# A change to a kernel

A Trainium2 kernel in Tile. Each change is traced through the code before it is run; then its result is given, and at the end why.

## The inputs

From the reference program:

~~~python
D_MODEL = 1024
BATCH = 1
SEQ = 256
DEPTH = 1
D_MIX = D_MODEL
HEAD_DIM = 64
NSA_HEADS = 8
NSA_KV_HEADS = 2
NSA_WIDTH = NSA_HEADS * HEAD_DIM
KV_W = NSA_KV_HEADS * HEAD_DIM
CONV_GROUPS = 8
CONV_WIDTH = D_MIX - NSA_WIDTH
CONV_K = 3
CMP_BLK = 32
CMP_STRIDE = 16
SEL_BLK = 64
SEL_TOPN = 8
WINDOW = 512
Q_BLK = 64
FORCE_SCORE = 1e4
REL_BUCKETS = 32
REL_MAX_DIST = 128
PEER_HEADS = 8
PEER_NKEYS = 128
PEER_EXPERTS = PEER_NKEYS * PEER_NKEYS
PEER_QDIM = 128
PEER_TOPK = 16
PEER_CHUNK = 128
EPS = 1e-6
IN_SIZES = (NSA_WIDTH, KV_W, KV_W, KV_W, KV_W, KV_W, KV_W, NSA_HEADS * 3,
            CONV_WIDTH, CONV_WIDTH, CONV_WIDTH)
IN_COLS = sum(IN_SIZES)
SPLIT_POINTS = tuple(int(v) for v in np.cumsum(IN_SIZES)[:-1])
kernel_name = 'hybrid_nsa_shortconv_peer'
_drawn_inputs = setup_inputs
def setup_inputs(seed: int = 0) -> dict:
    key = jax.random.key(seed)
    ks = jax.random.split(key, 24)
    L, D, dh = DEPTH, D_MODEL, HEAD_DIM
    def nrm(k, shape, s):
        return jax.random.normal(k, shape, jnp.float32) * s
    def gain(k, shape):
        return 1.0 + 0.05 * jax.random.normal(k, shape, jnp.float32)
    return {
        'x': nrm(ks[0], (BATCH, SEQ, D), 1.0),
        'c': nrm(ks[1], (BATCH, D), 1.0),
        'ln_mix_g': gain(ks[2], (L, D)),
        'ln_ffn_g': gain(ks[3], (L, D)),
        'w_mod': nrm(ks[4], (L, D, 6 * D), 0.5 * D ** -0.5),
        'b_mod': nrm(ks[5], (L, 6 * D), 0.02),
        'w_in': nrm(ks[6], (L, D, IN_COLS), D ** -0.5),
        'cmp_pe_k': nrm(ks[7], (L, CMP_BLK, dh), 0.1),
        'cmp_pe_v': nrm(ks[8], (L, CMP_BLK, dh), 0.1),
        'cmp_wk1': nrm(ks[9], (L, CMP_BLK * dh, dh), (CMP_BLK * dh) ** -0.5),
        'cmp_wk2': nrm(ks[10], (L, dh, dh), dh ** -0.5),
        'cmp_wv1': nrm(ks[11], (L, CMP_BLK * dh, dh), (CMP_BLK * dh) ** -0.5),
        'cmp_wv2': nrm(ks[12], (L, dh, dh), dh ** -0.5),
        'conv_w': nrm(ks[13], (L, CONV_K, 1, CONV_WIDTH), CONV_K ** -0.5),
        'norm_attn_g': gain(ks[14], (L, NSA_WIDTH)),
        'norm_conv_g': gain(ks[15], (L, CONV_WIDTH)),
        'w_out': nrm(ks[16], (L, D_MIX, D), D_MIX ** -0.5),
        'peer_wq': nrm(ks[17], (L, D, PEER_HEADS * PEER_QDIM), D ** -0.5),
        'peer_keys': nrm(ks[18], (L, PEER_HEADS, 2, PEER_NKEYS, PEER_QDIM // 2), (PEER_QDIM // 2) ** -0.5),
        'peer_u': nrm(ks[19], (L, PEER_EXPERTS, D), D ** -0.5),
        'peer_v': nrm(ks[20], (L, PEER_EXPERTS, D), PEER_HEADS ** -0.5),
        'rel_table': nrm(ks[21], (REL_BUCKETS, NSA_HEADS), 0.5),
        'ln_final_g': gain(ks[22], (D,)),
    }
def setup_inputs(seed=0):
    import zlib
    import numpy as np
    out = dict(_drawn_inputs(seed))
    spreads = {}
    factors = {'ln_ffn_g': 4.015,
     'cmp_pe_k': 8.0,
     'cmp_pe_v': 3.886,
     'norm_attn_g': 4.927,
     'norm_conv_g': 4.572}
    for name, (base, spread) in spreads.items():
        noise = np.random.default_rng([zlib.crc32(name.encode()), seed]).standard_normal(out[name].shape)
        drawn = base * np.exp(spread * noise) if base else spread * noise
        out[name] = __import__('jax').numpy.asarray(drawn.astype(out[name].dtype))
    for name, factor in factors.items():
        out[name] = (out[name] * factor).astype(out[name].dtype)
    return out
~~~

## The kernel

This version passes the check below. Parts that the changes do not touch are left out, as marked.

~~~python
import math
from contextlib import ExitStack
from itertools import chain, zip_longest
import numpy as np
import concourse.bass as bass
import concourse.tile as tile
from concourse import mybir
from concourse.masks import make_identity
F32 = mybir.dt.float32
F32R = mybir.dt.float32r
F16 = mybir.dt.float16
I32 = mybir.dt.int32
U32 = mybir.dt.uint32
AF = mybir.ActivationFunctionType
OP = mybir.AluOpType
AX = mybir.AxisListType.X
PSUM = bass.MemoryType.PSUM
DRAM = bass.MemoryType.DRAM
T = 256
D = 1024
KT_ = 8
H = 8
NE = 128
XA = 74
EPS = 1e-6
NEG = -1e30
FREE = 1.3
GSC = 2.0 ** 15
(V_C, V_G1, V_G2, V_SH1, V_SC1, V_SH2, V_SC2) = range(0, 56, 8)
V_GA, V_GC, V_CW = 56, 60, 64
NVEC = 76
def layer(nc, tc, d, dbg=None):
    V, S, G, E, Q = nc.vector, nc.scalar, nc.gpsimd, nc.tensor, nc.sync
    es = ExitStack()
    def pool(name, bufs=1, space=None, stack=es, side=None):
        kw = {"space": space} if space is not None else {}
        if side:
            kw["side"] = side
        return stack.enter_context(tc.tile_pool(name=name, bufs=bufs, **kw))
    def show(name, ap):
        if dbg and name in dbg:
# ... lines 42 to 47 stand in the diff
    def weights(src, n=D):
        raw = wst.tile([128, n], F32, name="wraw", bufs=4)
        Q.dma_start(raw, src)
        return raw
    def split(raw, name="w", p=wst, bufs=3):
        n = raw.shape[1]
        hi = p.tile([128, n], F32R, name=name + "hi", tag=name + "hi", bufs=bufs)
        lo = p.tile([128, n], F32R, name=name + "lo", bufs=bufs)
        if act_busy[0]:
            act_busy[0] -= 1
            V.tensor_copy(hi, raw)
        else:
            S.copy(hi, raw)
        V.tensor_sub(lo, raw, hi.bitcast(F32))
        return hi, lo
    win, wv = d["win"], d["wv"]
# ... lines 64 to 69 stand in the diff
    act_busy = [0]
    def ahead(n=3):
        while order and len(ready) < n:
            src, w = order.pop(0)
            ready.append(split(weights(src, w)))
    def next_weights():
        ahead()
        return ready.pop(0)
    hs = ExitStack()
    hp_ = pool("hT", stack=hs, side="right")
    fs = ExitStack()
    f = pool("front", stack=fs)
    aw = pool("awork", stack=fs)
# ... lines 83 to 88 stand in the diff
    oneh = f.tile([33, 384], F32, name="oneh")
    S.dma_start(oneh, d["oneh"])
    S.preload_act_table_set("natural_log_exp_and_others")
    ones = const.tile([128, 128], F32, name="ones")
    V.memset(ones, 1.0)
    ident = const.tile([128, 128], F32, name="ident")
    make_identity(nc, ident)
    def rstd_steps(out, sums, n, name, rest=None, p=None):
        w = sums.shape[1]
        t = (p or aw).tile([128, 4, w], F32, name=name, bufs=1)
        V.tensor_scalar(t[:, 0], sums, 1.0 / n, EPS if rest is None else rest, op0=OP.mult, op1=OP.add)
        S.activation(t[:, 1], t[:, 0], AF.Ln)
        S.activation(t[:, 2], t[:, 1], AF.Exp, scale=-0.5)
        yield
        if w == 1:
            V.scalar_tensor_tensor(t[:, 3], t[:, 2], t[:, 0], t[:, 2], op0=OP.mult, op1=OP.mult)
# ... lines 105 to 107 left out
        yield
        V.tensor_scalar(t[:, 3], t[:, 3], -0.5, 1.5, op0=OP.mult, op1=OP.add)
        yield
        V.tensor_mul(out, t[:, 2], t[:, 3])
        yield
    def rstd(*args):
        for _ in rstd_steps(*args):
            pass
    cact = const.tile([128, KT_], F32, name="cact")
    ct = f.tile([128, KT_], F32, name="ct")
    S.activation(ct, vec[:, V_C:V_C + 8], AF.Exp, scale=-1.0)
    V.tensor_scalar(ct, ct, 1.0, None, op0=OP.add)
    V.reciprocal(ct, ct)
# ... lines 121 to 141 stand in the diff
        for n in range(2):
            p = psp.tile([128, 512], F32, name=tag, bufs=2)
            mm(p, ones, acc[:, n * 512:(n + 1) * 512], True, True)
# ... lines 145 to 229 stand in the diff
        return p
    KT = f.tile([128, 528], F32, name="KT")
    vc = f.tile([64, 64], F32, name="vc")
    cw1 = [f.tile([128, 16, 64], F32, name="cw1%d" % s, tag="wohi", bufs=4) for s in range(2)]
    cw2 = f.tile([64, 2, 64], F32, name="cw2")
    Ys = []
    for s in range(2):
        Y = f.tile([128, 4, 144], F32, name="Y%d" % s)
        G.memset(Y, 0.0)
        p = project()
        Q.dma_start(Y[:, 2, 0:16], d["pe"][:, s])
        pv = p.rearrange("p (t a) -> p a t", a=2)
        for g in range(2):
            for a in range(2):
                S.copy(Y[a * 64:(a + 1) * 64, g, 0:128], pv[g * 64:(g + 1) * 64, a])
        Ys.append(Y)
        if s == 0:
            for i in range(2):
                Q.dma_start(cw1[i], d["cw1"][:, i])
            Q.dma_start(cw2, d["cw2"])
    def compress(s):
        hp = ps.tile([64, 4, 2, 16], F32, name="pt", bufs=1)
# ... lines 252 to 257 stand in the diff
        V.tensor_scalar(t[:, 0], z[:, 0:2, 0], z[:, 2, 0, 0:1], None, op0=OP.add)
# ... lines 259 to 272 stand in the diff
                mm(p[g * 64:(g + 1) * 64, 0:16], cw2[:, 0], hid[:, g, 0:16], True, True)
            S.copy(KT[:, 0:16], p[:, 0:16])
# ... lines 275 to 301 stand in the diff
                wh, wl = (w[:, kk * 280:(kk + 1) * 280] for w in (whi, wlo))
                mm(pv[a], hh, wh, k + kk == 0, False)
# ... lines 304 to 311 stand in the diff
    G.iota(rowi, pattern=[[0, 1]], base=0, channel_multiplier=1, allow_small_or_imprecise_dtypes=True)
    V.tensor_scalar(rowi, rowi, 31.0, None, op0=OP.is_ge)
    V.tensor_scalar(gate[:, 0, 0:24:3], gate[:, 0, 0:24:3], rowi, None, op0=OP.mult)
    mc = [f.tile([128, 4, T], F32R, name="mchi"), f.tile([128, 4, T], F32R, name="mclo")]
    sums = [f.tile([128, T], F32, name="sumc"), f.tile([128, T], F32, name="suma")]
    def square(i, c, src):
        if c == 0:
            S.activation(sums[i], src, AF.Square)
        else:
# ... lines 321 to 347 stand in the diff
            mm(p[:, a:a + 1], sums[i][:, a * 128:(a + 1) * 128], ones[:, 0:1], True, True)
# ... lines 349 to 481 stand in the diff
    i2T = gp.tile([128, T], F16, name="i2T")
    gT = [gp.tile([128, T], F16, name="gThi"), gp.tile([128, T], F16, name="gTlo")]
    iot = gp.tile([128, 128, 4], F16, name="iot")
    Ba = pool("Ba").tile([128, T // 4, XA, 4], F32, name="Ba")
    ps = pool("psg", space=PSUM)
    tk = ExitStack()
    k = pool("topk", stack=tk)
    kps = pool("pstk", space=PSUM, stack=tk)
    iof = k.tile([128, 128, 4], F32, name="iof")
    G.iota(iof, pattern=[[1, 128], [0, 4]], base=0, channel_multiplier=0, allow_small_or_imprecise_dtypes=True)
    V.tensor_copy(iot, iof)
# ... lines 493 to 499 stand in the diff
            p = [kps.tile([128, 2, 128], F32, name="pk", bufs=2) for s in range(2)]
            for a in range(2):
                for s in range(2):
                    half = slice(s * 64, (s + 1) * 64)
                    mm(p[s][:, a], q[half, a * 128:(a + 1) * 128], pk[half, h], True, True)
            for s in range(2):
                S.copy(sco[:, :, h, s], p[s])
        q = None
        for h in range(H):
            whi, wlo = next_weights()
            p = kps.tile([128, T], F32, name="pq", bufs=2)
            for kk in range(KT_):
                prod3(p, whi, wlo, kk, kk, kk == 0, kk == KT_ - 1)
# ... lines 513 to 515 left out
            S.copy(q, p)
            yield
        yield
        score(q, H - 1)
    def topk():
        v = k.tile([128, 16, 2, 16], F32, name="tv")
        ix = k.tile([128, 16, 2, 16], U32, name="tix")
        lo8, hi8 = slice(0, 8), slice(8, 16)
# ... lines 524 to 583 left out
        for th in range(16):
# ... lines 585 to 588 left out
            yield 1.10
            V.tensor_reduce(eid[:, th], e, axis=AX, op=OP.add)
            yield 1.80
# ... lines 592 to 594 left out
        for a in range(2):
            ts = slice(a * 128, (a + 1) * 128)
            p = kps.tile([128, 2, 128], F32, name="pk", bufs=2)
            E.transpose(p[:, 0], eid[:, a * 8:(a + 1) * 8].rearrange("p h j -> p (h j)"), ident)
            E.transpose(p[:, 1], w[:, a * 8:(a + 1) * 8].rearrange("p h j -> p (h j)"), ident)
            V.tensor_copy(ei[:, 0, ts], p[:, 0])
            ws = k.tile([128, 128], F32, name="ws", bufs=2)
            V.tensor_scalar(ws, p[:, 1], GSC, None, op0=OP.mult)
            V.tensor_copy(gT[0][:, ts], ws)
            V.tensor_sub(gT[1][:, ts], ws, gT[0][:, ts])
# ... lines 605 to 608 left out
        yield 0.90
    def gelu_tile(B, j):
        whi, wlo = next_weights()
        p = ps.tile([128, T], F32, name="ps", bufs=2)
        for kk in range(KT_):
            prod3(p, whi, wlo, kk, kk, kk == 0, kk == KT_ - 1)
# ... lines 615 to 621 stand in the diff
        mod_rows(acc, bias, bias, kps, "pq")
        V.tensor_scalar(bias, bias, 1.0 / GSC, None, op0=OP.mult)
        G.dma_start(gt2d, bias)
        yield 0.6
    gt2d = dram.tile([128, D], F32, name="gt2d")
    steps, gates = topk(), last_gate()
    for h, _ in enumerate(queries()):
        if h == H:
            gelu_tile(Ba, 0)
        if h > 1:
            next(steps)
            next(steps)
            next(steps)
    show("sco", sco)
    free = 0.0
    for i in range(1, XA):
        gelu_tile(Ba, i)
        free += FREE
        if i % 6 == 5:
            free -= next(gates, 0.0)
        while free > 0:
            free -= next(steps, 1.0)
    for _ in chain(steps, gates):
        pass
# ... lines 646 to 649 left out
    acc = [[ops.tile([128, 512], F32, name="acc%d%d" % (a, n)) for n in range(2)] for a in range(2)]
# ... lines 651 to 653 left out
    class Gate:
        def __init__(self, B, e0, n):
            self.B, self.e0, self.n = B, e0, n
            self.tb, self.hot, self.sums = 0, None, None
        def onehots(self):
# ... lines 659 to 661 left out
            ts, n, e0 = slice(self.tb * 8, self.tb * 8 + 8), self.n, self.e0
# ... lines 663 to 700 left out
    def split_acts(i):
# ... lines 702 to 704 left out
        src = B[:, :, j:j + 2, :].rearrange("p b e t -> p e b t")
# ... lines 706 to 713 left out
    def out_tile(i, acts, w, a, ns=(0, 1)):
        (ah, al), (vh, vl) = acts, w
        ts = slice(a * 128, (a + 1) * 128)
# ... lines 717 to 719 left out
    gate = Gate(Ba, 0, XA)
# ... lines 721 to 732 left out
    gate = Gate(Bb, XA, NE - XA)
    gate.onehots()
    for i in range(0, NE - 2, 2):
        gate.multiply()
        later = split_acts(i + 2)
# ... lines 738 to 749 left out
        if i == XA - 4:
# ... lines 751 to 755 left out
            lnf = fin.tile([128, D], F32, name="lnf")
            Q.dma_start(x1, x1d)
            Q.dma_start(g2, gt2d)
            row_bias(2, lnf)
            S.preload_act_table_set("natural_log_exp_and_others")
    w = [next_weights() for _ in range(3)]
    last = list(zip((NE - 3, NE - 2, NE - 1), (acts, later, later), w))
    for tiles, a, n in ((last[:2], 0, 0), (last[:2], 0, 1), (last[2:], 0, 0), (last[2:], 0, 1), (last, 1, 0), (last, 1, 1)):
        for i, t, wt in tiles:
            out_tile(i, t, wt, a, (n,))
    ms = fin.tile([128, 2, 8], F32, name="ms")
    y = fin.tile([128, 2, D], F32, name="y")
    def residual(a, n, c0=0, c1=512):
        cs = slice(n * 512 + c0, n * 512 + c1)
        t = fin.tile([128, c1 - c0], F32, name="ft%d" % c0)
        V.tensor_mul(t, acc[a][n][:, c0:c1], g2[:, cs])
        yield
        V.tensor_add(x1[:, a, cs], x1[:, a, cs], t)
        yield
    def squares(a, i, c0, c1, out):
        S.activation(out[:, :c1 - c0], x1[:, a, c0:c1], AF.Square, accum_out=ms[:, a, i:i + 1])
    def gather(a, i):
        V.tensor_scalar(ms[:, a, 4 + i:5 + i], ms[:, a, i:i + 1], 1.0 / D, ms[:, a, 3 + i:4 + i] if i else EPS,
                        op0=OP.mult, op1=OP.add)
    def norm(a, i):
# ... lines 781 to 789 stand in the diff
    run(residual(0, 1))
    squares(0, 1, 512, 1024, acc[0][1])
    G.tensor_mul(y[:, 0, 512:], x1[:, 0, 512:], lnf[:, 512:])
    gather(0, 0)
    res, nrm = residual(1, 0), norm(0, 1)
    next(res)
    next(nrm)
    next(res)
    squares(1, 0, 0, 512, acc[0][0])
    G.tensor_mul(y[:, 1, :512], x1[:, 1, :512], lnf[:, :512])
    ra, rb = residual(1, 1, 0, 256), residual(1, 1, 256, 512)
    next(nrm)
    next(ra)
    next(nrm)
    next(rb)
    next(nrm)
    next(ra)
    squares(1, 1, 512, 768, acc[0][1])
    gather(1, 0)
    next(rb)
    squares(1, 2, 768, 1024, acc[0][0])
    r0, r1 = ms[:, 0, 7:8], ms[:, 1, 7:8]
    V.tensor_scalar(y[:, 0, :512], y[:, 0, :512], r0, None, op0=OP.mult)
    store(0, Q, 0, 512)
# ... lines 814 to 837 left out
def _layout(x, c, ln_mix_g, ln_ffn_g, w_mod, b_mod, w_in, cmp_pe_k, cmp_pe_v, cmp_wk1, cmp_wk2, cmp_wv1, cmp_wv2,
# ... lines 839 to 848 left out
    vec = np.concatenate([col(np.asarray(c)[0]), col(ln_mix_g[0]), col(ln_ffn_g[0]), col(bm[0]), col(bm[1]),
# ... lines 850 to 855 left out
    wo = np.asarray(w_out)[0]
    wo = np.concatenate([wo[:512][perm], wo[512:]], axis=0).reshape(8, 128, 1024)
# ... lines 858 to 879 left out
~~~

## The check

Each version is built for the chip and then run in the instruction-level simulator with its race detector on. The run must end, and the outputs must be finite and agree with the reference within bounds. A version can fail by a data race, a semaphore race, a deadlock, NaN or inf, wrong values, a read of memory that it has not written, or a refusal by the build. The simulator fills memory that was never written with NaN and refuses most reads of bytes that still belong to an earlier tile. Tile gives a tile its slot at its first write; tiles of one tag take their slots in the order in which the code first writes them, while other ready work may be reordered; a deadlock over slots is found when the kernel is built.

## Change 1, to the kernel above

~~~diff
--- before.py
+++ after.py
@@ -42,6 +42,7 @@
             Q.dma_start(dbg[name], ap)
     def mm(out, lhsT, rhs, start, stop):
         E.matmul(out, lhsT, rhs, start=start, stop=stop)
+    es.enter_context(tc.manual_schedule())
     const = pool("const")
     dram = pool("dram", space=DRAM)
     wst = pool("wst")
@@ -64,6 +65,7 @@
     order = [(win[i], D) for i in (4, 5, 0, 1, 2, 3, 6, 7)]
     order += [(wv[:, k * 280:(k + 2) * 280], 560) for k in range(0, KT_, 2)]
     order += [(win[i + c], D) for c in range(4) for i in (16, 12, 8)]
+    order += [(d["w_out"][k], D) for k in range(3)]
     order += [(d["wq"][h], D) for h in range(H)] + [(d["ut"][i], D) for i in range(NE)]
     order += [(d["v"][i], D) for i in range(NE)]
     ready = []
@@ -83,6 +85,9 @@
     ps = pool("psf", space=PSUM, stack=fs)
     vec = const.tile([128, NVEC], F32, name="vec")
     S.dma_start(vec, d["vec"])
+    xn = f.tile([128, 2, D], F32, name="x")
+    for a in range(2):
+        Q.dma_start(xn[:, a], d["x"][a * 128:(a + 1) * 128])
     rel = f.tile([33, H], F32, name="rel")
     V.memset(rel, NEG)
     S.dma_start(rel[:32], d["rel"])
@@ -121,21 +126,21 @@
     V.tensor_mul(cact, vec[:, V_C:V_C + 8], ct)
     def mod_tile(j, k):
         return d["w_mod"][k * 128:(k + 1) * 128, j * D:(j + 1) * D]
-    def mod_steps(j, acc, eng, load):
-        for k in range(KT_):
-            w = load(mod_tile(j, k))
-            if k == 0:
-                S.activation(acc, w, AF.Copy, scale=cact[:, 0:1])
-            elif eng is V:
-                V.scalar_tensor_tensor(acc, w, cact[:, k:k + 1], acc, op0=OP.mult, op1=OP.add)
-            else:
-                S.activation(w, w, AF.Copy, scale=cact[:, k:k + 1])
-                eng.tensor_add(acc, acc, w)
-            yield 1.2
-    def mod_cols(p, acc):
-        for k in range(KT_):
-            E.matmul(p[:, k:k + 1], acc[:, k * 128:(k + 1) * 128], ones[:, 0:1], start=k == 0,
-                     stop=k == KT_ - 1, skip_group_check=True)
+    def gather_mod(acc, w, k):
+        if k == 0:
+            V.tensor_scalar(acc, w, cact[:, 0:1], None, op0=OP.mult)
+        else:
+            V.scalar_tensor_tensor(acc, w, cact[:, k:k + 1], acc, op0=OP.mult, op1=OP.add)
+    def mod_cols(acc, k0, k1):
+        p = ps.tile([128, k1 - k0], F32, name="pj", bufs=2)
+        for k in range(k0, k1):
+            E.matmul(p[:, k - k0:k - k0 + 1], acc[:, k * 128:(k + 1) * 128], ones[:, 0:1], start=k == k0,
+                     stop=k == k1 - 1, skip_group_check=True)
+        return p
+    def mod_vec(j, acc, vb):
+        o = const.tile([128, KT_], F32, name="mod%d" % j)
+        V.tensor_add(o, mod_cols(acc, 0, KT_), vec[:, vb:vb + KT_])
+        return o
     def row_bias(row, out, queue=Q):
         queue.dma_start(out, bass.AP(tensor=d["rows"].tensor, offset=d["rows"].offset + row * D, ap=[[0, 128], [1, D]]))
     def mod_rows(acc, out, bias, psp, tag):
@@ -145,85 +150,90 @@
             V.tensor_add(out[:, n * 512:(n + 1) * 512], p, bias[:, n * 512:(n + 1) * 512])
     def macc():
         return f.tile([128, D], F32, name="macc", bufs=4)
+    ms1 = f.tile([128, 2], F32, name="ms1")
+    r1 = f.tile([128, 2], F32, name="r1")
+    xs = [macc() for a in range(2)]
+    for a in range(2):
+        S.activation(xs[a], xn[:, a], AF.Square, accum_out=ms1[:, a:a + 1])
+    rstd(r1, ms1, D, "rs1")
+    xT = f.tile([128, KT_, T], F32, name="xT", tag="xT")
+    for a in range(2):
+        S.activation(xs[a], xn[:, a], AF.Copy, scale=r1[:, a:a + 1])
+    for k in range(0, KT_, 2):
+        pt = ps.tile([128, 2, T], F32, name="sc", bufs=2)
+        for kk in range(2):
+            for a in range(2):
+                E.transpose(pt[:, kk, a * 128:(a + 1) * 128], xs[a][:, (k + kk) * 128:(k + kk + 1) * 128], ident)
+        S.copy(xT[:, k:k + 2], pt)
     skew = dram.tile([128, 384], F32, name="skew")
     rels = f.tile([33, 16, H], F32, name="rels")
-    V.tensor_copy(rels, rel.unsqueeze(1).to_broadcast([33, 16, H]))
+    V.tensor_scalar(rels, rel.unsqueeze(1).to_broadcast([33, 16, H]), -1.0, None, op0=OP.mult)
     p = ps.tile([128, 384], F32, name="sc", bufs=2)
     mm(p, rels.rearrange("p r h -> p (r h)"), oneh, True, True)
     sk = f.tile([128, 384], F32, name="sk")
     S.copy(sk, p)
     S.dma_start(skew, sk)
     Wb = f.tile([128, H, T], F32, name="Wb")
-    xn = f.tile([128, 2, D], F32, name="x")
-    mod1 = []
-    for j, vb in ((0, V_SH1), (1, V_SC1)):
-        acc = macc()
-        for k in range(KT_):
-            w = weights(mod_tile(j, k))
-            if k == 0:
-                V.tensor_scalar(acc, w, cact[:, 0:1], None, op0=OP.mult)
-            else:
-                V.scalar_tensor_tensor(acc, w, cact[:, k:k + 1], acc, op0=OP.mult, op1=OP.add)
-            if j == 0 and k == 3:
-                Q.dma_start(xn, d["x"].rearrange("(a p) d -> p a d", p=128))
-        mod1.append((j, acc, vb))
-        if j == 0:
-            junk = aw.tile([128, D], F32, name="junk", tag="junk", bufs=1)
-            ms1 = f.tile([128, 2], F32, name="ms1")
-            r1 = f.tile([128, 2], F32, name="r1")
-            for a in range(2):
-                S.activation(junk, xn[:, a], AF.Square, accum_out=ms1[:, a:a + 1])
-            rstd(r1, ms1, D, "rs1")
-            xT = f.tile([128, KT_, T], F32, name="xT", tag="xT")
-            xs = [macc() for a in range(2)]
-            for a in range(2):
-                S.activation(xs[a], xn[:, a], AF.Copy, scale=r1[:, a:a + 1])
-            for k in range(0, KT_, 2):
-                pt = ps.tile([128, 2, T], F32, name="sc", bufs=2)
-                for kk in range(2):
-                    for a in range(2):
-                        E.transpose(pt[:, kk, a * 128:(a + 1) * 128],
-                                    xs[a][:, (k + kk) * 128:(k + kk + 1) * 128], ident)
-                S.copy(xT[:, k:k + 2], pt)
-    ahead(2)
-    def mod_vec(j, acc, vb):
-        p = ps.tile([128, KT_], F32, name="pj", bufs=2)
-        mod_cols(p, acc)
-        o = const.tile([128, KT_], F32, name="mod%d" % j)
-        V.tensor_add(o, p, vec[:, vb:vb + KT_])
-        return o
-    sh1, sc1 = [mod_vec(*m) for m in mod1]
+    acc = macc()
+    for k in range(KT_):
+        gather_mod(acc, weights(mod_tile(1, k)), k)
     A1 = const.tile([128, KT_], F32, name="A1")
-    V.scalar_tensor_tensor(A1, sc1, 1.0, vec[:, V_G1:V_G1 + 8], op0=OP.add, op1=OP.mult)
+    sh1 = const.tile([128, KT_], F32, name="sh1")
+    pA = mod_cols(acc, 0, KT_)
+    acc = macc()
+    for k in range(KT_ - 1):
+        gather_mod(acc, weights(mod_tile(0, k)), k)
+        if k == 4:
+            V.tensor_add(A1, pA, vec[:, V_SC1:V_SC1 + KT_])
+            V.scalar_tensor_tensor(A1, A1, 1.0, vec[:, V_G1:V_G1 + 8], op0=OP.add, op1=OP.mult)
+    w = weights(mod_tile(0, KT_ - 1))
+    for k0, k1 in ((0, 2), (2, KT_)):
+        cs = slice(k0 * 128, k1 * 128)
+        V.scalar_tensor_tensor(acc[:, cs], w[:, cs], cact[:, KT_ - 1:KT_], acc[:, cs], op0=OP.mult, op1=OP.add)
+    ahead(1)
     hT = [hp_.tile([128, KT_, T], F32R, name=n) for n in ("hhi", "hlo")]
-    def modulate(parts):
-        ts = []
-        for hi, lo, src, A, sh in parts:
-            t = aw.tile(list(src.shape), F32, name="ht", bufs=4)
-            V.tensor_scalar(t, src, A, sh, op0=OP.mult, op1=OP.add)
-            S.copy(hi, t)
-            ts.append(t)
-        for t, (hi, lo, *_) in zip(ts, parts):
-            V.tensor_sub(lo, t, hi.bitcast(F32))
-    for k in range(0, KT_, 2):
-        modulate([(hT[0][:, i], hT[1][:, i], xT[:, i], A1[:, i:i + 1], sh1[:, i:i + 1]) for i in (k, k + 1)])
+    for k0, k1 in ((0, 2), (2, KT_)):
+        V.tensor_add(sh1[:, k0:k1], mod_cols(acc, k0, k1), vec[:, V_SH1 + k0:V_SH1 + k1])
+        for k in range(k0, k1, 2):
+            t = aw.tile([128, 2, T], F32, name="ht", tag="pts", bufs=2)
+            for i in range(2):
+                S.activation(hT[0][:, k + i], xT[:, k + i], AF.Identity, scale=A1[:, k + i:k + i + 1],
+                             bias=sh1[:, k + i:k + i + 1])
+            V.tensor_scalar(t[:, 0], xT[:, k], A1[:, k:k + 1], sh1[:, k:k + 1], op0=OP.mult, op1=OP.add)
+            S.activation(t[:, 1], xT[:, k + 1], AF.Identity, scale=A1[:, k + 1:k + 2], bias=sh1[:, k + 1:k + 2])
+            for i in range(2):
+                V.tensor_sub(hT[1][:, k + i], t[:, i], hT[0][:, k + i].bitcast(F32))
     def prod3(out, whi, wlo, k_w, k_h, first, last, n=T, off=0):
         hh, hl = hT[0][:, k_h, off:off + n], hT[1][:, k_h, off:off + n]
         mm(out, whi[:, k_w * 128:(k_w + 1) * 128], hh, first, False)
         mm(out, whi[:, k_w * 128:(k_w + 1) * 128], hl, False, False)
         mm(out, wlo[:, k_w * 128:(k_w + 1) * 128], hh, False, last)
-    def side_load(src):
-        w = f.tile([128, D], F32, name="mraw", bufs=2)
-        Q.dma_start(w, src)
-        return w
     accs = {j: macc() for j in (2, 3, 4)}
     def side_mods():
-        for j in (2, 3, 4):
-            yield from mod_steps(j, accs[j], G, side_load)
+        tiles = [(j, k) for j in (2, 3, 4) for k in range(KT_)]
+        def load(n):
+            if n == len(tiles):
+                return None
+            w = f.tile([128, D], F32, name="mraw", bufs=2)
+            Q.dma_start(w, mod_tile(*tiles[n]))
+            return w
+        w = load(0)
+        yield
+        for n, (j, k) in enumerate(tiles):
+            later = load(n + 1)
+            cs = cact[:, k:k + 1]
+            o = w if k else accs[j]
+            if n % 2:
+                G.tensor_tensor(o, w, cs.to_broadcast([128, D]), op=OP.mult)
+            else:
+                S.activation(o, w, AF.Copy, scale=cs)
+            if k:
+                G.tensor_add(accs[j], accs[j], w)
+            w = later
+            yield
     side = side_mods()
     def project():
         whi, wlo = next_weights()
-        next(side, None)
         p = ps.tile([128, T], F32, name="pj", bufs=2)
         for k in range(KT_):
             prod3(p, whi, wlo, k, k, k == 0, k == KT_ - 1)
@@ -252,6 +262,7 @@
         for j in range(16):
             ya = Ys[s][:, :, j:j + 128].rearrange("p g (n e) -> p g n e", e=8)[:, :, :, 0]
             mm(hp, cw1[s][:, j, :], ya.unsqueeze(2).to_broadcast([128, 4, 2, 16]), j == 0, j == 15)
+        yield
         z = aw.tile([64, 4, 2, 16], F32, name="cz", bufs=2)
         S.copy(z[:, 0:3], hp[:, 0:3])
         t = aw.tile([64, 5, 2, 16], F32, name="cg", bufs=2)
@@ -259,14 +270,14 @@
         V.tensor_mul(t[:, 1], t[:, 0], t[:, 0])
         V.tensor_scalar(t[:, 1], t[:, 1], 0.044715, 1.0, op0=OP.mult, op1=OP.add)
         V.tensor_mul(t[:, 1], t[:, 1], t[:, 0])
+        yield
         S.activation(t[:, 2], t[:, 1], AF.Exp, scale=-2.0 * math.sqrt(2.0 / math.pi))
         V.tensor_scalar(t[:, 2], t[:, 2], 1.0, None, op0=OP.add)
         V.reciprocal(t[:, 3], t[:, 2])
         hid = f.tile([64, 2, 32], F32, name="hid%d" % s)
         G.memset(hid, 0.0)
         V.tensor_mul(hid[:, :, 0:15], t[:, 0, :, 0:15], t[:, 3, :, 0:15])
-        return hid
-    def compress_out(s, hid):
+        yield
         p = ps.tile([128, 128], F32, name="pt", bufs=1)
         if s == 0:
             for g in range(2):
@@ -275,27 +286,112 @@
         else:
             mm(p[0:64, 0:64], hid, cw2[:, 1], True, True)
             S.copy(vc, p[0:64, 0:64])
+        yield
     qT = f.tile([128, 4, T], F32, name="qT")
     def query(c):
-        S.activation(qT[:, c], project(), AF.Copy, scale=0.125)
-    query(0)
-    hid0 = compress(0)
-    query(1)
-    hid1 = compress(1)
-    query(2)
-    for i in range(0, 128, 16):
-        G.dma_start(Wb[i:i + 16], bass.AP(tensor=skew.tensor, offset=skew.offset + 127 - i,
-                                          ap=[[384 * H - 1, 16], [384, H], [1, T]]))
-    compress_out(0, hid0)
-    query(3)
-    compress_out(1, hid1)
-    S.copy(KT[:, 16:272], project())
-    S.copy(KT[:, 272:528], project())
+        p = project()
+        yield
+        S.activation(qT[:, c], p, AF.Copy, scale=-0.125)
+        yield
+    def keys(i):
+        p = project()
+        yield
+        S.copy(KT[:, i:i + T], p)
+        yield
+    def run(*gens):
+        for _ in zip_longest(*gens):
+            pass
+    com = [compress(s) for s in range(2)]
+    next(side)
+    for i, steps in enumerate((query(0), query(1), query(2), query(3), keys(16), keys(272))):
+        next(steps)
+        if i < 4:
+            next(com[0])
+        if i == 1:
+            for j in range(0, 128, 16):
+                Q.dma_start(Wb[j:j + 16], bass.AP(tensor=skew.tensor, offset=skew.offset + 127 - j,
+                                                  ap=[[384 * H - 1, 16], [384, H], [1, T]]))
+        next(steps)
+        if i >= 3:
+            next(com[1])
+            next(side)
+    Pc = [f.tile([128, 2, 32], F32, name="Pc%d" % i) for i in range(2)]
+    for t in Pc:
+        G.memset(t, 0.0)
+    gate = f.tile([128, 2, 24], F32, name="gate")
     vg = f.tile([128, 2, 256], F32, name="vg")
-    gate = f.tile([128, 2, 24], F32, name="gate")
+    class Unit:
+        def __init__(self, c, qt):
+            self.c, self.qt = c, qt
+            self.nk, self.ncm = 128 * (qt + 1), 15 if qt else 7
+            self.heads, self.PT = [], []
+        def scores(self, g):
+            c, nk = self.c, self.nk
+            gs = slice(g * 64, (g + 1) * 64)
+            sc = ps.tile([128, 2, 512], F32, name="sc", bufs=2)
+            qa = qT[gs, c, self.qt * 128:(self.qt + 1) * 128]
+            mm(sc[:, 0, 0:16 + nk], qa, KT[gs, 0:16 + nk], True, True)
+            mm(sc[:, 1, 16:16 + nk], qa, KT[gs, 272:272 + nk], True, True)
+            Sb = aw.tile([128, 2, T], F32, name="Sb", bufs=3)
+            Sc = aw.tile([128, 16], F32, name="Sc", bufs=4)
+            m = aw.tile([128, 3, 3], F32, name="sm", bufs=4)
+            self.heads.append((sc, Sb, Sc, m))
+        def exps(self, g):
+            nk, ncm, h = self.nk, self.ncm, g * 4 + self.c
+            sc, Sb, Sc, m = self.heads[g]
+            k0 = 31 if self.qt else 159
+            for b in range(2):
+                V.tensor_tensor_reduce(Sb[:, b, :nk], sc[:, b, 16:16 + nk], Wb[:, h, T - nk:], 1.0, -NEG,
+                                       OP.add, OP.min, m[:, 0, b + 1:b + 2])
+            V.tensor_tensor_reduce(Sc[:, :ncm], sc[:, 0, :ncm], Wb[:, h, k0:k0 + 16 * (ncm - 1) + 1:16], 1.0, -NEG,
+                                   OP.add, OP.min, m[:, 0, 0:1])
+            for b in range(2):
+                S.activation(Sb[:, b, :nk], Sb[:, b, :nk], AF.Exp, scale=-1.0, bias=m[:, 0, b + 1:b + 2],
+                             accum_out=m[:, 1, b + 1:b + 2])
+            S.activation(Sc[:, :ncm], Sc[:, :ncm], AF.Exp, scale=-1.0, bias=m[:, 0, 0:1], accum_out=m[:, 1, 0:1])
+        def weigh(self):
+            nk, ncm = self.nk, self.ncm
+            for g in range(2):
+                h = g * 4 + self.c
+                sc, Sb, Sc, m = self.heads[g]
+                V.reciprocal(m[:, 2], m[:, 1])
+                V.tensor_mul(m[:, 2], m[:, 2], gate[:, self.qt, h * 3:h * 3 + 3])
+                V.tensor_scalar(Pc[self.qt][:, g, :ncm], Sc[:, :ncm], m[:, 2, 0:1], None, op0=OP.mult)
+                for b in range(2):
+                    V.tensor_scalar(Sb[:, b, :nk], Sb[:, b, :nk], m[:, 2, b + 1:b + 2], None, op0=OP.mult)
+        def turn(self, g):
+            qt, Sb = self.qt, self.heads[g][1]
+            pt = ps.tile([128, 2, qt + 1, 128], F32, name="pt", bufs=1)
+            for b in range(2):
+                for kt in range(qt + 1):
+                    E.transpose(pt[:, b, kt], Sb[:, b, kt * 128:(kt + 1) * 128], ident)
+            pts = aw.tile([128, 2, qt + 1, 128], F32, name="pts", bufs=2)
+            S.copy(pts, pt)
+            self.PT.append(pts)
+        def turn_compressed(self):
+            pct = ps.tile([64, 128], F32, name="pt", bufs=1)
+            E.transpose(pct, Pc[self.qt].rearrange("p g n -> p (g n)"), ident)
+            self.pcs = aw.tile([64, 128], F32, name="pcs", bufs=2)
+            S.copy(self.pcs, pct)
+        def values(self, oT):
+            qt, ncm = self.qt, self.ncm
+            for g in range(2):
+                o = oT[g * 64:(g + 1) * 64, qt * 128:(qt + 1) * 128]
+                mm(o, vc[g * 32:g * 32 + ncm], self.pcs[g * 32:g * 32 + ncm], True, False)
+                for b in range(2):
+                    for kt in range(qt + 1):
+                        mm(o, vg[:, kt, b * 128 + g * 64:b * 128 + (g + 1) * 64], self.PT[g][:, b, kt], False,
+                           b == 1 and kt == qt)
+    units = [Unit(c, qt) for c in range(4) for qt in range(2)]
+    for g in range(2):
+        units[0].scores(g)
+    for g in range(2):
+        units[0].exps(g)
     pv = [ps.tile([128, 280], F32, name="pj", bufs=2) for a in range(2)]
     for k in range(0, KT_, 2):
         whi, wlo = next_weights()
+        if k == 4:
+            next(com[1])
         for kk in range(2):
             for a in range(2):
                 hh, hl = (hT[i][:, k + kk, a * 128:(a + 1) * 128] for i in range(2))
@@ -304,8 +400,8 @@
                 mm(pv[a], hh, wl, False, False)
                 mm(pv[a], hl, wh, False, k + kk == KT_ - 1)
     for a in range(2):
+        S.activation(gate[:, a], pv[a][:, 256:280], AF.Exp, scale=-1.0)
         S.copy(vg[:, a], pv[a][:, :256])
-        S.activation(gate[:, a], pv[a][:, 256:280], AF.Exp, scale=-1.0)
     V.tensor_scalar(gate, gate, 1.0, None, op0=OP.add)
     V.reciprocal(gate, gate)
     rowi = f.tile([128, 1], F32, name="rowi")
@@ -321,27 +417,6 @@
             t = aw.tile([128, T], F32, name="sq", bufs=2)
             S.activation(t, src, AF.Square)
             G.tensor_add(sums[i], sums[i], t)
-    def conv():
-        for c in range(4):
-            chs = aw.tile([128, T], F32, name="chs", bufs=2)
-            S.copy(chs, project())
-            yield
-            z = aw.tile([128, 2 + T], F32, name="cvz", bufs=2)
-            G.memset(z[:, 0:2], 0.0)
-            V.tensor_mul(z[:, 2:], project(), chs)
-            y = aw.tile([128, T], F32, name="cvy", bufs=2)
-            cw = lambda i: vec[:, V_CW + i * 4 + c:V_CW + i * 4 + c + 1]
-            V.tensor_scalar(y, z[:, 2:], cw(2), None, op0=OP.mult)
-            V.scalar_tensor_tensor(y, z[:, 1:1 + T], cw(1), y, op0=OP.mult, op1=OP.add)
-            V.scalar_tensor_tensor(y, z[:, 0:T], cw(0), y, op0=OP.mult, op1=OP.add)
-            yield
-            oc = aw.tile([128, T], F32, name="oc", bufs=1)
-            V.tensor_mul(oc, project(), y)
-            square(0, c, oc)
-            gc = vec[:, V_GC + c:V_GC + c + 1]
-            S.activation(mc[0][:, c], oc, AF.Copy, scale=gc)
-            V.scalar_tensor_tensor(mc[1][:, c], oc, gc, mc[0][:, c].bitcast(F32), op0=OP.mult, op1=OP.subtract)
-            yield
     def group_rstd(i, name):
         p = ps.tile([128, 2], F32, name="pj", bufs=2)
         for a in range(2):
@@ -349,133 +424,172 @@
         r = f.tile([128, 2], F32, name=name)
         rstd(r, p, 512, name + "t")
         return r
-    Pc = [f.tile([128, 2, 32], F32, name="Pc%d" % i) for i in range(2)]
-    for t in Pc:
-        G.memset(t, 0.0)
-    def attend(c, qt, oT):
-        nk = 128 * (qt + 1)
-        ncm = 15 if qt else 7
-        pc = Pc[qt]
-        PT = []
-        for g in range(2):
-            h = g * 4 + c
-            gs = slice(g * 64, (g + 1) * 64)
-            sc = ps.tile([128, 2, 512], F32, name="sc", bufs=2)
-            qa = qT[gs, c, qt * 128:(qt + 1) * 128]
-            mm(sc[:, 0, 0:16 + nk], qa, KT[gs, 0:16 + nk], True, True)
-            mm(sc[:, 1, 16:16 + nk], qa, KT[gs, 272:272 + nk], True, True)
-            Sb = aw.tile([128, 2, T], F32, name="Sb", bufs=3)
-            Sc = aw.tile([128, 16], F32, name="Sc", bufs=3)
-            V.tensor_tensor(Sb[:, :, :nk], sc[:, :, 16:16 + nk],
-                            Wb[:, h, T - nk:].unsqueeze(1).to_broadcast([128, 2, nk]), op=OP.add)
-            k0 = 31 if qt else 159
-            V.tensor_tensor(Sc[:, :ncm], sc[:, 0, :ncm], Wb[:, h, k0:k0 + 16 * (ncm - 1) + 1:16], op=OP.add)
-            m = aw.tile([128, 3, 3], F32, name="sm", bufs=3)
-            V.tensor_reduce(m[:, 0, 1:3], Sb[:, :, :nk], axis=AX, op=OP.max, negate=True)
-            V.tensor_reduce(m[:, 0, 0:1], Sc[:, :ncm], axis=AX, op=OP.max, negate=True)
-            for b in range(2):
-                S.activation(Sb[:, b, :nk], Sb[:, b, :nk], AF.Exp, bias=m[:, 0, b + 1:b + 2],
-                             accum_out=m[:, 1, b + 1:b + 2])
-            S.activation(Sc[:, :ncm], Sc[:, :ncm], AF.Exp, bias=m[:, 0, 0:1], accum_out=m[:, 1, 0:1])
-            V.reciprocal(m[:, 2], m[:, 1])
-            V.tensor_mul(m[:, 2], m[:, 2], gate[:, qt, h * 3:h * 3 + 3])
-            V.tensor_scalar(pc[:, g, :ncm], Sc[:, :ncm], m[:, 2, 0:1], None, op0=OP.mult)
-            for b in range(2):
-                V.tensor_scalar(Sb[:, b, :nk], Sb[:, b, :nk], m[:, 2, b + 1:b + 2], None, op0=OP.mult)
-            pt = ps.tile([128, 2, qt + 1, 128], F32, name="pt", bufs=1)
-            for b in range(2):
-                for kt in range(qt + 1):
-                    E.transpose(pt[:, b, kt], Sb[:, b, kt * 128:(kt + 1) * 128], ident)
-            pts = aw.tile([128, 2, qt + 1, 128], F32, name="pts", bufs=3)
-            S.copy(pts, pt)
-            PT.append(pts)
-        pct = ps.tile([64, 128], F32, name="pt", bufs=1)
-        E.transpose(pct, pc.rearrange("p g n -> p (g n)"), ident)
-        pcs = aw.tile([64, 128], F32, name="pcs", bufs=2)
-        S.copy(pcs, pct)
-        for g in range(2):
-            gs = slice(g * 64, (g + 1) * 64)
-            o = oT[gs, qt * 128:(qt + 1) * 128]
-            mm(o, vc[g * 32:g * 32 + ncm], pcs[g * 32:g * 32 + ncm], True, False)
-            for b in range(2):
-                for kt in range(qt + 1):
-                    mm(o, vg[:, kt, b * 128 + g * 64:b * 128 + (g + 1) * 64], PT[g][:, b, kt], False,
-                       b == 1 and kt == qt)
+    def out_weights(k):
+        return split(weights(d["w_out"][k]), "wo", f, 4)
+    def out_products(m, w, a, c0, c1):
+        p = ps.tile([128, c1 - c0], F32, name="pj", bufs=2)
+        ts = slice(a * 128, (a + 1) * 128)
+        for k in range(4):
+            mm(p, m[0][:, k, ts], w[k][0][:, c0:c1], k == 0, False)
+            mm(p, m[0][:, k, ts], w[k][1][:, c0:c1], False, False)
+            mm(p, m[1][:, k, ts], w[k][0][:, c0:c1], False, k == 3)
+        return p
+    gt1 = f.tile([128, D], F32, name="gt1")
+    def add_out(p, r, a, c0, c1):
+        t = aw.tile([128, c1 - c0], F32, name="cot", bufs=2)
+        V.scalar_tensor_tensor(t, p, r[:, a:a + 1], gt1[:, c0:c1], op0=OP.mult, op1=OP.mult)
+        V.tensor_add(xn[:, a, c0:c1], xn[:, a, c0:c1], t)
+    nside = [1]
+    def more_side(n):
+        while nside[0] < n:
+            next(side, None)
+            nside[0] += 1
+    def conv():
+        bias = aw.tile([128, D], F32, name="mbias", tag="junk", bufs=1)
+        row_bias(0, bias)
+        w = []
+        for c in range(4):
+            p = project()
+            yield
+            chs = aw.tile([128, T], F32, name="chs", bufs=2)
+            S.copy(chs, p)
+            if c > 1:
+                w.append(out_weights(2 + 2 * (c - 2) + 2))
+            yield
+            p = project()
+            yield
+            z = aw.tile([128, 2 + T], F32, name="cvz", bufs=2)
+            G.memset(z[:, 0:2], 0.0)
+            V.tensor_mul(z[:, 2:], p, chs)
+            y = aw.tile([128, T], F32, name="cvy", bufs=2)
+            cw = lambda i: vec[:, V_CW + i * 4 + c:V_CW + i * 4 + c + 1]
+            V.tensor_scalar(y, z[:, 2:], cw(2), None, op0=OP.mult)
+            V.scalar_tensor_tensor(y, z[:, 1:1 + T], cw(1), y, op0=OP.mult, op1=OP.add)
+            V.scalar_tensor_tensor(y, z[:, 0:T], cw(0), y, op0=OP.mult, op1=OP.add)
+            if c > 1:
+                w.append(out_weights(2 + 2 * (c - 2) + 3))
+            yield
+            p = project()
+            yield
+            oc = aw.tile([128, T], F32, name="oc", bufs=1)
+            V.tensor_mul(oc, p, y)
+            square(0, c, oc)
+            gc = vec[:, V_GC + c:V_GC + c + 1]
+            S.activation(mc[0][:, c], oc, AF.Copy, scale=gc)
+            V.scalar_tensor_tensor(mc[1][:, c], oc, gc, mc[0][:, c].bitcast(F32), op0=OP.mult, op1=OP.subtract)
+            if c == 3:
+                more_side(10)
+                mod_rows(accs[2], gt1, bias, ps, "pj")
+                rc = group_rstd(0, "rc")
+            yield
+        for a in range(2):
+            for n in range(2):
+                p = out_products(mc, w, a, n * 512, n * 512 + 512)
+                yield
+                add_out(p, rc, a, n * 512, n * 512 + 512)
+                yield
     mah = f.tile([128, 2, 4, T], F32R, name="mah", tag="xT")
     ma = [mah[:, 0], mah[:, 1]]
-    gt1 = f.tile([128, D], F32, name="gt1")
-    ms2 = f.tile([128, 2, 2], F32, name="ms2")
-    r2 = f.tile([128, 2], F32, name="r2")
-    def out_proj(m, k0, evac):
-        w = [split(weights(d["w_out"][k0 + k]), "wo", f, 4) for k in range(4)]
-        for a in range(2):
-            for n in range(2):
-                ns = slice(n * 512, (n + 1) * 512)
-                ts = slice(a * 128, (a + 1) * 128)
-                p = ps.tile([128, 512], F32, name="pj", bufs=2)
-                for k in range(4):
-                    mm(p, m[0][:, k, ts], w[k][0][:, ns], k == 0, False)
-                    mm(p, m[0][:, k, ts], w[k][1][:, ns], False, False)
-                    mm(p, m[1][:, k, ts], w[k][0][:, ns], False, k == 3)
-                evac(p, a, n, ns)
-                yield
-    def add_out(p, r, a, ns):
-        t = aw.tile([128, 512], F32, name="cot", bufs=2)
-        V.scalar_tensor_tensor(t, p, r[:, a:a + 1], gt1[:, ns], op0=OP.mult, op1=OP.mult)
-        V.tensor_add(xn[:, a, ns], xn[:, a, ns], t)
-    def conv_out(p, a, n, ns):
-        add_out(p, rc, a, ns)
-    def attn_out(p, a, n, ns):
-        add_out(p, ra, a, ns)
-        j2 = aw.tile([128, 512], F32, name="j2", tag="junk", bufs=1)
-        S.activation(j2, xn[:, a, ns], AF.Square, accum_out=ms2[:, a, n:n + 1])
-        if n == 0:
-            V.tensor_scalar(ms2[:, a, 0:1], ms2[:, a, 0:1], 1.0 / D, EPS, op0=OP.mult, op1=OP.add)
-            return
-        rstd(r2[:, a:a + 1], ms2[:, a, 1:2], D, "rs2%d" % a, ms2[:, a, 0:1])
+    fill = conv()
+    for u, unit in enumerate(units):
+        c, qt = unit.c, unit.qt
+        if qt == 0:
+            oT = ps.tile([128, T], F32, name="oT", bufs=1)
+        if u == 0:
+            next(fill)
+            unit.weigh()
+            next(fill)
+        after = units[u + 1] if u + 1 < len(units) else None
+        for g in range(2):
+            unit.turn(g)
+            if after:
+                after.scores(g)
+        unit.turn_compressed()
+        if after:
+            for g in range(2):
+                after.exps(g)
+        next(fill, None)
+        if after:
+            after.weigh()
+        more_side(nside[0] + 2)
+        next(fill, None)
+        unit.values(oT)
+        if qt:
+            square(1, c, oT)
+            ga = vec[:, V_GA + c:V_GA + c + 1]
+            S.activation(ma[0][:, c], oT, AF.Copy, scale=ga)
+            V.scalar_tensor_tensor(ma[1][:, c], oT, ga, ma[0][:, c].bitcast(F32), op0=OP.mult, op1=OP.subtract)
+        next(fill, None)
+        more_side(nside[0] + 1)
+        next(fill, None)
+    for _ in fill:
+        pass
+    more_side(25)
+    ahead()
+    w = [ready.pop(0) for _ in range(3)] + [out_weights(3)]
+    sh2 = mod_vec(3, accs[3], V_SH2)
+    A2 = mod_vec(4, accs[4], V_SC2)
+    V.scalar_tensor_tensor(A2, A2, 1.0, vec[:, V_G2:V_G2 + 8], op0=OP.add, op1=OP.mult)
+    ra = group_rstd(1, "ra")
+    ms2 = f.tile([128, 2, 8], F32, name="ms2")
+    def attn_out(p, a, i, c0, c1):
+        add_out(p, ra, a, c0, c1)
+        j = aw.tile([128, 512], F32, name="j2", tag="junk", bufs=1)
+        S.activation(j[:, :c1 - c0], xn[:, a, c0:c1], AF.Square, accum_out=ms2[:, a, i:i + 1])
+    def gather_squares(a, i):
+        V.tensor_scalar(ms2[:, a, 4 + i:5 + i], ms2[:, a, i:i + 1], 1.0 / D, ms2[:, a, 3 + i:4 + i] if i else EPS,
+                        op0=OP.mult, op1=OP.add)
+    def diagonal(a, i):
+        rstd(ms2[:, a, 7:8], ms2[:, a, i:i + 1], D, "rs2%d" % a, ms2[:, a, 3 + i:4 + i])
         dg = aw.tile([128, 128], F32, name="dg", bufs=2)
-        V.tensor_scalar(dg, ident, r2[:, a:a + 1], None, op0=OP.mult)
+        V.tensor_scalar(dg, ident, ms2[:, a, 7:8], None, op0=OP.mult)
+        return dg
+    def norm_turned(a, dg):
+        out = []
         for k in range(0, KT_, 4):
             p = ps.tile([128, 4, 128], F32, name="sc", bufs=2)
             for kk in range(4):
                 mm(p[:, kk], xn[:, a, (k + kk) * 128:(k + kk + 1) * 128], dg, True, True)
-            ts = slice(a * 128, (a + 1) * 128)
-            modulate([(hT[0][:, i, ts], hT[1][:, i, ts], p[:, i - k], A2[:, i:i + 1], sh2[:, i:i + 1])
-                      for i in range(k, k + 4)])
-    mah = f.tile([128, 2, 4, T], F32R, name="mah", tag="xT")
-    ma = [mah[:, 0], mah[:, 1]]
-    fill = conv()
-    def attention(c, nfill):
-        oT = ps.tile([128, T], F32, name="oT", bufs=1)
-        for qt in range(2):
-            attend(c, qt, oT)
-            for _ in range(nfill):
-                next(fill, None)
-        square(1, c, oT)
-        ga = vec[:, V_GA + c:V_GA + c + 1]
-        S.activation(ma[0][:, c], oT, AF.Copy, scale=ga)
-        V.scalar_tensor_tensor(ma[1][:, c], oT, ga, ma[0][:, c].bitcast(F32), op0=OP.mult, op1=OP.subtract)
-    for c in range(3):
-        attention(c, 2)
-    for _ in side:
-        pass
-    bias = aw.tile([128, D], F32, name="mbias", tag="junk", bufs=1)
-    row_bias(0, bias)
-    mod_rows(accs[2], gt1, bias, ps, "pj")
-    rc = group_rstd(0, "rc")
-    fill = out_proj(mc, 4, conv_out)
-    attention(3, 2)
-    sh2, sc2 = mod_vec(3, accs[3], V_SH2), mod_vec(4, accs[4], V_SC2)
-    A2 = const.tile([128, KT_], F32, name="A2")
-    V.scalar_tensor_tensor(A2, sc2, 1.0, vec[:, V_G2:V_G2 + 8], op0=OP.add, op1=OP.mult)
-    ra = group_rstd(1, "ra")
-    for _ in out_proj(ma, 0, attn_out):
-        pass
+            out.append(p)
+        return out
+    def modulate2(a, pts):
+        ts = slice(a * 128, (a + 1) * 128)
+        t = aw.tile([128, KT_, 128], F32, name="ht2", bufs=1)
+        for k in range(4):
+            V.tensor_scalar(t[:, k], pts[0][:, k], A2[:, k:k + 1], sh2[:, k:k + 1], op0=OP.mult, op1=OP.add)
+            S.copy(hT[0][:, k, ts], t[:, k])
+            V.tensor_sub(hT[1][:, k, ts], t[:, k], hT[0][:, k, ts].bitcast(F32))
+            yield
+        for k in range(4, 8):
+            S.activation(t[:, k], pts[1][:, k - 4], AF.Identity, scale=A2[:, k:k + 1], bias=sh2[:, k:k + 1])
+            S.copy(hT[0][:, k, ts], t[:, k])
+            V.tensor_sub(hT[1][:, k, ts], t[:, k], hT[0][:, k, ts].bitcast(F32))
+            yield
+    p0 = out_products(ma, w, 0, 0, 512)
+    p1 = out_products(ma, w, 0, 512, 1024)
+    attn_out(p0, 0, 0, 0, 512)
+    gather_squares(0, 0)
+    p2 = out_products(ma, w, 1, 0, 512)
+    attn_out(p1, 0, 1, 512, 1024)
+    dg = diagonal(0, 1)
+    p3 = out_products(ma, w, 1, 512, 768)
+    attn_out(p2, 1, 0, 0, 512)
+    gather_squares(1, 0)
+    pts = norm_turned(0, dg)
+    p4 = out_products(ma, w, 1, 768, 1024)
+    attn_out(p3, 1, 1, 512, 768)
+    gather_squares(1, 1)
+    mod = modulate2(0, pts)
+    for _ in range(4):
+        next(mod)
+    attn_out(p4, 1, 2, 768, 1024)
+    dg = diagonal(1, 2)
+    run(mod)
+    run(modulate2(1, norm_turned(1, dg)))
     x1d = dram.tile([128, 2, D], F32, name="x1d")
     G.dma_start(x1d, xn)
     show("x1", xn)
     fs.close()
-    es.enter_context(tc.manual_schedule())
     sl = ExitStack()
     gp = pool("gidx")
     i1T = gp.tile([128, T], F16, name="i1T")
@@ -493,7 +607,7 @@
     io50 = k.tile([128, 50], F32, name="io50")
     G.iota(io50, pattern=[[1, 50]], base=0, channel_multiplier=0, allow_small_or_imprecise_dtypes=True)
     pk = k.tile([128, H, 128], F32, name="pk")
-    Q.dma_start(pk, d["pk"])
+    G.dma_start(pk, d["pk"])
     sco = k.tile([128, 2, H, 2, 128], F32, name="sco")
     def queries():
         def score(q, h):
@@ -615,7 +729,9 @@
         S.activation(B[:, :, j, :], p.rearrange("p (b t) -> p b t", t=4), AF.Gelu_apprx_tanh)
     def last_gate():
         acc = k.tile([128, D], F32, name="gacc")
-        yield from mod_steps(5, acc, V, weights)
+        for j in range(KT_):
+            gather_mod(acc, weights(mod_tile(5, j)), j)
+            yield 1.2
         bias = k.tile([128, D], F32, name="gbias")
         row_bias(1, bias, G)
         yield 0.0
@@ -781,9 +897,6 @@
         return rstd_steps(ms[:, a, 7:8], ms[:, a, i:i + 1], D, "rs3%d" % a, ms[:, a, 3 + i:4 + i], fin)
     def store(a, eng, c0, c1):
         eng.dma_start(d["out"][a * 128:(a + 1) * 128, c0:c1], y[:, a, c0:c1])
-    def run(*gens):
-        for _ in zip_longest(*gens):
-            pass
     run(residual(0, 0))
     squares(0, 0, 0, 512, acc[0][0])
     G.tensor_mul(y[:, 0, :512], x1[:, 0, :512], lnf[:, :512])
~~~

### Trace

1. Hunks in order.
 - `tc.manual_schedule()` moves to the top, so the front now runs in written order.
 - `order` gains three `w_out` tiles (tags `whi`/`wlo`).
 - `xn` loads early as two DMAs. `mod_steps` becomes `gather_mod`, and `mod_cols` allocates its own `pj` tile.
 - The norm and transposes come before the modulation vectors. Relative bias and `qT` are negated. `hT` is built partly by ACT, sharing tag `pts`.
 - `side_mods` prefetches into `mraw` (2 slots) and multiplies on G or S.
 - `compress`, `query` and `keys` become generators. `Wb` DMAs move to Q.
 - `Unit` replaces `attend`. `tensor_tensor_reduce` with `min` replaces add plus max.
 - `conv` is split finer and includes its output projection. The tail runs p0..p4, `diagonal`, `norm_turned` and `modulate2`.
 - `pk` loads on G. `last_gate` uses `gather_mod`. `run` moves up.

2. Written order means that a slot wait on a reader written later can be a deadlock: it is one if that reader stands behind the waiting write. `macc` (4): xs0, xs1, acc(j=1) and acc(j=0) fill it. `accs[2]` takes xs0's slot, `accs[3]` takes xs1's, and `accs[4]` takes that of acc(j=1). The transposes and `mod_cols(acc, 0, KT_)` are already written. Closed.

3. Weight ring, 3 slots. Calls to `next_weights`: Y 2, queries 4, keys 2, wv 4, conv 12, total 24. `order` before `w_out` has 8+4+12 = 24. At call 24 `ready` holds #24, #25, #26, and #26 takes #23's slot, whose products are written. The later `ahead()` splits #27 into #24's slot, also consumed. The three pops are therefore `w_out[0..2]`, and `out_weights(3)` completes the set. The next ring write comes in `queries()`, after p4's products. Closed.

4. `wohi` (4): cw1[0], cw1[1], then wo4, wo5 (c=2: 2+0+2=4, then 5), then wo6, wo7 in the cw1 slots. Both compress products are written by i==3 of the query loop. `out_weights(3)` takes wo4's slot after `for _ in fill: pass`. Each tile is 4096 bytes. Closed.

5. PSUM banks: `pj` 2, `sc` 2×2, `pt` 1, `oT` 1, total 8. `[128, 4, 128]` fits an `sc` slot. No ninth bank is needed.

6. `pj` order. `pA` is read at k==4 of the next loop, with no other `pj` written between. In each of `query`, `keys` and `conv` the product is read at its next step, at most one open. `pv` holds both slots through its loop. Does anything take a third? The only insertion is `next(com[1])`, which uses `pt`; then S reads both. At the tail p0 and p1 fill the slots, `attn_out(p0)` precedes p2, `attn_out(p1)` precedes p3, and `attn_out(p2)` precedes p4. Closed.

7. `pt` (1 slot). com[0] advances at i=0,1,2,3: hp, its copy at i=1, its `p` at i=3 with the KT copy. com[1]'s hp is written later in i=3, copied at i=4, hid finished at i=5, and `vc` written at k==4. `turn` copies its `pt` at once. The first `values` follows `vc`. Closed.

8. `Unit`. `sc` #3 and #4 reuse #1 and #2, read by the earlier `exps`. `Sb` (3): the next unit's second tile, #4, takes #1's slot, and `turn(0)` and `turn(1)` are written before `after.exps`. `Sc` and `sm` have 4 each: #5 needs unit 0's `weigh`, written earlier. `pts` (2) and its sharing with `ht`: both PT tiles are read in `values` before the next `turn`. `Pc[qt]` is rewritten only after `turn_compressed` of the older unit. `oT` is rewritten after the qt==1 reads. Closed.

9. Side tiles. The first `next(side)` only loads tile 0; i=3,4,5 process n=0,1,2. `nside` starts at 1, so does `more_side(10)` finish j=2? Nine further calls bring the count to 12, at least 8. `more_side(25)` brings it to 24 with `next(side, None)` absorbing extras. For `mraw`, load n+1 takes the slot of n-1, whose add is written. At k=0 (n=0, 8, 16, all even) ACT writes `accs[j]` itself. G reads only SBUF. Closed.

10. Sign. `qT` carries -0.125 and `rels` -1, so PSUM plus `Wb` is the negative score. The `min` is minus the maximum, and `Exp` with scale -1 and that bias gives exp(s - max). Only one tensor input comes from PSUM, as the Trainium skill's PSUM page requires of VectorE. The compressed branch uses the same `qT` and `Wb`. Closed.

11. Fully masked compressed rows. Does the initial value `-NEG` win over the data? If `Wb` exceeded 1e30, every exp would be 0, the reciprocal inf, and inf times the zeroed gate NaN. `rel` holds float32(-1e30), its negation is exact, and a one-hot product times 1.0 gives the same float. Adding a score of ordinary size changes nothing at 1e30. The min equals the data, each exp is 1 and the sum is finite. This rests on `oneh` being one-hot, in omitted host lines, and on exact fp32 products.

12. Front values. ACT writes `xs` twice in program order, tracked. `sh1` columns 0:2 and 2:8 come from `acc` slices both updated before `mod_cols`. Within a `mod_cols` tile the first `start` clears the bank's bits and later columns overwrite, as the Trainium skill's PSUM page describes. `hT` hi comes from ACT and `t[:, 0]` from VectorE; any last-bit difference is absorbed in lo.

13. `ms2`. a=0: column 4 = sq0/D+EPS, and `diagonal(0, 1)` adds column 4. a=1: column 4, then column 5 = sq1/D + column 4, and `diagonal(1, 2)` reads column 5. All are written before being read. `norm_turned(0)` follows both attn_out calls of a=0. The third `sc` tile of the tail, in `norm_turned(1)`, follows `run(mod)`; so does the second `ht2` (1 slot). `junk`: `mbias` is read by `mod_rows` before `j2`. Closed.

14. `mah` shares `xT` (8 KiB both), and the last `xT` read is in the modulation. Space: `ht` drops 4 KiB, `pts` drops 2 KiB, `ht2` adds 4 KiB; small tiles aside this does not grow.

15. `conv` has 24+8 = 32 steps and the loop offers 34, then drains. `w` has four entries, 4..7, when `out_products(mc, ...)` starts, and `rc` and `gt1` are written at c==3. `skew` is written on the ACT queue and read on Q; the handle and pattern are unchanged, the issuing queue differs.

16. Weighing: no slot wait points at a later reader, and no value is read before its writer. The riskiest new access is the `min` with initial `-NEG` on fully masked rows, closed by the exact 1e30 from `rels`. What is left is the builder's acceptance of `tensor_tensor_reduce` in this form. The forecast is a pass.

Verdict before the run: it passes the check (chance of passing: 77 in 100).

### Result

The version passed the check.

## Why change 1 passed

A near version deadlocked:

~~~text
DeadlockException: Deadlock detected!
Tile pj_1888 (needed by I-1889, InstMatmult from kernel.py::44) is waiting for a slot of tag 'pj' (without tag= or offset=, a tile's tag is its name) of pool 'psf' (bufs=2); all of that tag's slots are held by pj_1866, pj_1877.
Tile whi_1849 (needed by I-1851, InstTensorCopy from kernel.py::61) is waiting for a slot of tag 'whi' (without tag= or offset=, a tile's tag is its name) of pool 'wst' (bufs=3); all of that tag's slots are held by whi_1498, whi_1588, whi_1843.
[cut]
~~~

From that version to this one:

~~~diff
--- before.py
+++ after.py
@@ -526,5 +526,6 @@
         pass
     more_side(25)
-    w = [next_weights() for _ in range(3)] + [out_weights(3)]
+    ahead()
+    w = [ready.pop(0) for _ in range(3)] + [out_weights(3)]
     sh2 = mod_vec(3, accs[3], V_SH2)
     A2 = mod_vec(4, accs[4], V_SC2)
~~~

The easiest place to break is the weight ring at the start of the attention projection. `split` gives `whi` and `wlo` three slots. `order` now has three `w_out` tiles behind the 24 that the front consumes, so after the last `project()` `ready` holds `w_out` 0 and 1. In this version `ahead()` splits only `w_out` 2, into the slot of the last conv weight, whose products are already written. The three `ready.pop(0)` then write nothing.

The near version called `next_weights()` three times, and each call tops `ready` up before it pops. The second call therefore split `wq` 0 while all three slots held `w_out` tiles whose readers, `out_products(ma, w, ...)`, are written later. The message shows this: `whi_1849` waits for `whi_1498`, `whi_1588`, `whi_1843`. Under `tc.manual_schedule()` the later work on those engines stays behind it.

Counting the ids by the code, `pj_1866` and `pj_1877` are likely the `mod_vec` tiles and `pj_1888` is likely the one in `group_rstd`; their `V.tensor_add` readers stand behind the blocked `V.tensor_sub(lo, ...)`.

The rule, from the message and the code: in written order, a tile's first write must not need a slot whose last reader is written later and stands behind that write, on the same engine or through work of other engines.

The trace in hindsight. The forecast was right. Step 3 decided it: it counted 24 calls, placed `w_out` 2 in a consumed slot and saw that the pops refill nothing before p4. Step 11 rested on left-out host lines for `oneh`, and step 16 left open whether the builder accepts `tensor_tensor_reduce` in this form. The pass settles both for this check's inputs; on a chip they are not run.

To carry over. When a helper that prefetches before it pops feeds several tiles held together under a manual schedule, count the splits it makes while they are held against the tag's `bufs`, and find each displaced tile's last reader in written order.
